# A change to a kernel

A Trainium2 kernel in raw Bass. Each change is traced through the code before it is run; then its result is given, and at the end why.

## The inputs

From the reference program:

~~~python
D_MODEL = 1024
BATCH = 1
SEQ = 1024
DEPTH = 2
GRID_W = 64
CTX_LEN = 256
N_HEADS = 8
N_KV_HEADS = 2
HEAD_DIM = 64
GROUP = N_HEADS // N_KV_HEADS
ATTN_W = N_HEADS * HEAD_DIM
KV_W = N_KV_HEADS * HEAD_DIM
SHORT_W = 512
SHORT_K = 3
CONF_W = 512
CONF_K = 31
N_BRANCH = 3
Q_BLOCK = 128
ROPE_THETA = 10000.0
RMS_EPS = 1e-6
LN_EPS = 1e-5
SPLIT_SIZES = (ATTN_W, KV_W, KV_W, ATTN_W,
               SHORT_W, SHORT_W, SHORT_W, SHORT_W,
               CONF_W, CONF_W, CONF_W,
               N_BRANCH * D_MODEL)
D_IN = sum(SPLIT_SIZES)
K_LO = ATTN_W
V_HI = ATTN_W + 2 * KV_W
kernel_name = "hybrid_gqa_shortconv_conformer_dit_block"
_drawn_inputs = setup_inputs
def setup_inputs(seed: int = 0) -> dict:
    key = jax.random.key(seed)
    ks = jax.random.split(key, 24)
    f32 = jnp.float32
    beta = (8.0 * DEPTH) ** -0.25
    def nrm(k, shape, scale):
        return jax.random.normal(k, shape, f32) * scale
    return {
        "x": nrm(ks[0], (BATCH, SEQ, D_MODEL), 1.0),
        "c": nrm(ks[1], (BATCH, D_MODEL), 1.0),
        "ctx": nrm(ks[2], (BATCH, CTX_LEN, D_MODEL), 1.0),
        "c_ctx": nrm(ks[3], (D_MODEL,), 1.0),
        "w_mod": nrm(ks[4], (DEPTH, D_MODEL, 3 * D_MODEL), D_MODEL ** -0.5),
        "b_mod": nrm(ks[5], (DEPTH, 3 * D_MODEL), 0.02),
        "w_in": nrm(ks[6], (DEPTH, D_MODEL, D_IN), D_MODEL ** -0.5),
        "q_gain": 1.0 + nrm(ks[7], (DEPTH, HEAD_DIM), 0.02),
        "k_gain": 1.0 + nrm(ks[8], (DEPTH, HEAD_DIM), 0.02),
        "w_proj_attn": nrm(ks[9], (DEPTH, ATTN_W, D_MODEL), beta * ATTN_W ** -0.5),
        "w_short_conv": nrm(ks[10], (DEPTH, SHORT_K, SHORT_W), SHORT_K ** -0.5),
        "w_proj_short": nrm(ks[11], (DEPTH, SHORT_W, D_MODEL), beta * SHORT_W ** -0.5),
        "w_conf_dw": nrm(ks[12], (DEPTH, CONF_K, CONF_W), CONF_K ** -0.5),
        "b_conf_dw": nrm(ks[13], (DEPTH, CONF_W), 0.02),
        "conf_ln_g": 1.0 + nrm(ks[14], (DEPTH, CONF_W), 0.02),
        "conf_ln_b": nrm(ks[15], (DEPTH, CONF_W), 0.02),
        "w_proj_conf": nrm(ks[16], (DEPTH, CONF_W, D_MODEL), beta * CONF_W ** -0.5),
        "b_proj_conf": nrm(ks[17], (DEPTH, D_MODEL), 0.02),
        "w_out": nrm(ks[18], (DEPTH, D_MODEL, D_MODEL), beta * D_MODEL ** -0.5),
        "post_ln_g": 1.0 + nrm(ks[19], (DEPTH, D_MODEL), 0.02),
        "post_ln_b": nrm(ks[20], (DEPTH, D_MODEL), 0.02),
    }
def setup_inputs(seed=0):
    import zlib
    import numpy as np
    out = dict(_drawn_inputs(seed))
    spreads = {}
    factors = {'ctx': 8.0,
     'c_ctx': 6.027,
     'b_mod': 6.147,
     'q_gain': 8.0,
     'k_gain': 8.0,
     'b_conf_dw': 8.0,
     'conf_ln_g': 58.661,
     'conf_ln_b': 53.441,
     'b_proj_conf': 35.364}
    for name, (base, spread) in spreads.items():
        noise = np.random.default_rng([zlib.crc32(name.encode()), seed]).standard_normal(out[name].shape)
        drawn = base * np.exp(spread * noise) if base else spread * noise
        out[name] = __import__('jax').numpy.asarray(drawn.astype(out[name].dtype))
    for name, factor in factors.items():
        out[name] = (out[name] * factor).astype(out[name].dtype)
    return out
~~~

## The kernel

This version passes the check below. Parts that the changes do not touch are left out, as marked.

~~~python
from contextlib import ExitStack
import numpy as np
import concourse.bass as bass
from concourse import mybir
F32 = mybir.dt.float32
F32R = mybir.dt.float32r
ACT = mybir.ActivationFunctionType
ALU = mybir.AluOpType
AX_X = mybir.AxisListType.X
P = 128
D = 1024
KD = D // P
LAT, CTX = 1024, 256
TALL = LAT + CTX
NTOK = TALL // P
DEPTH = 2
GRID_W = 64
HD = 64
NKV = 2
W3 = 512
KW = W3 // P
SHORT_K, CONF_K = 3, 31
SPAD, CPAD = SHORT_K // 2, CONF_K // 2
ALPHA = (2.0 * DEPTH) ** 0.25
# ... lines 25 to 28 left out
TL = [TALL] + [LAT] * (DEPTH - 1)
# ... lines 30 to 41 left out
I_QKV, I_G, I_ZA, I_CONF, I_SHORT, I_ZC, I_M, I_OUT, NJ = 0, 6, 30, 34, 42, 58, 62, 86, 102
N_PRE = 8
J0 = [0, NJ + N_PRE]
GRP = 512
V_PG, V_PB, V_BPC, V_CG, V_CB, V_BDW = 0, 8, 16, 24, 28, 32
V_WS = 36
V_WC = V_WS + KW * SHORT_K
V_BM = V_WC + KW * CONF_K
# ... lines 50 to 57 stand in the diff
PT0 = (1024, 3072)
S0 = 1536
O0 = 3584
TAPS = [t for t in range(CONF_K) if t != CPAD]
N_TAP = KW * len(TAPS)
TAPS_CONF, TAPS_SH, TAPS_SB = 12, 8, 10
def chunks(n):
    return [(c, min(512, n - c)) for c in range(0, n, 512)]
def segs(T):
# ... lines 67 to 79 stand in the diff
    return [(n + i, c, m) for i, (c, m) in enumerate(op_cols(l, op))]
def last_piece(l, op):
    return pieces(l, op)[-1][0]
def qkv_width(l, i):
    return TALL if i in (0, 5) else TL[l]
def wide(i):
    return W3 if I_M <= i < I_OUT else D
# ... lines 87 to 89 left out
def is_kept(n):
    l, i = tile_of(n)
    return l == DEPTH - 1 and i >= I_OUT + KD
# ... lines 93 to 97 left out
def gate_chunks(l):
    return [(g, c, m) for g in range(N_G) for c, m in chunks(TL[l]) if l == 0 or g < N_G - N_PRE or c >= GRP]
# ... lines 100 to 106 left out
def att_units(l):
    u = [(t, g, 0, NTOK) for t in range(LAT // P) for g in range(NKV)]
    if TL[l] > LAT:
# ... lines 110 to 153 left out
def fill_table(l):
# ... lines 155 to 160 left out
    for key, n in points:
        want += 512 * n
        first = at
# ... lines 164 to 176 left out
class Steps:
    def __init__(self, eng, sem):
        self.eng, self.sem, self.n = eng, sem, 0
    def done(self, ins):
        ins.then_inc(self.sem, 1)
        self.n += 1
        self.eng.wait_ge(self.sem, self.n)
def build(nc, hT_in, cvec, wmod, w8, w4, vecs, gains, rope, ident_in, outT):
    with ExitStack() as ctx:
# ... lines 186 to 200 left out
        HALF = KD * B5
        Uh = at("Uh", [P, KD, TALL], F32R, rU)
        Ul = at("Ul", [P, KD, TALL], F32R, rU + HALF)
        ACC = [at(f"ACC{l}", [P, KD, t], F32, rU) for l, t in enumerate(TL)]
        Mh = [at(f"Mh{l}", [P, KD, t], F32R, rU) for l, t in enumerate(TL)]
        YAh = [at(f"YAh{l}", [P, KW, t], F32R, rU + HALF) for l, t in enumerate(TL)]
        YAl = [at(f"YAl{l}", [P, KW, t], F32R, rU + HALF + KW * t * 4) for l, t in enumerate(TL)]
        Ml = [at(f"Ml{l}", [P, KD, t], F32R, rU + HALF) for l, t in enumerate(TL)]
# ... lines 209 to 219 left out
        stgP = [at(f"stgP{i}", [P, GRP], F32, rY + 4 * B5 + i * 2048) for i in range(N_PRE)]
        wmB = [at(f"wmB{i}", [P, D], F32, rY + i * 4096) for i in range(KD)]
        qo = at("qo", [P, NTOK, W3], F32, rX)
        cosT = [at("cosT0", [P, TALL], F32, rX), at("cosT1", [P, TALL], F32, rE + 2 * EW * 4)]
        sinT = [at("sinT0", [P, TALL], F32, rX + B5), at("sinT1", [P, TALL], F32, rE + 3 * EW * 4)]
        kT = at("kT", [P, NKV, TALL], F32R, rX + 20480)
        Vt = at("Vt", [P, NTOK, NKV, P], F32R, rX + 30720)
# ... lines 227 to 232 stand in the diff
        qd = [at(f"qd{i}", [P, 4, 2, HD], F32, rE + 4096 + i * 2048) for i in range(2)]
        qTh = [at(f"qTh{i}", [P, 512], F32R, rE + 8192 + i * 2048) for i in range(2)]
        qTl = [at(f"qTl{i}", [P, 512], F32R, rE + 12288 + i * 2048) for i in range(2)]
        ob = at("ob", [P, 512], F32, rE + 16384)
        PTh = [at(f"PTh{i}", [P, 512], F32R, rE + 18432 + i * 2048) for i in range(3)]
# ... lines 238 to 244 left out
        okh = [at(f"okh{i}", [P, D], F32R, o) for i, o in enumerate(keep)]
        okl = [at(f"okl{i}", [P, D], F32R, o + 4096) for i, o in enumerate(keep)]
        def split_of(n):
            l, i = tile_of(n)
            j = (i - I_OUT) % KD
            if l == DEPTH - 1 and i >= I_OUT and j < len(keep):
# ... lines 251 to 262 left out
        vec = small("vec", [P, DEPTH, NV])
# ... lines 264 to 266 left out
        mod = small("mod", [P, DEPTH, 3 * KD, 2])
# ... lines 268 to 277 left out
        hT1 = nc.dram_tensor("hT1", [KD, P, TALL], F32, kind="Internal").ap()
# ... lines 279 to 309 left out
        s_mean = sem("ln_mean")
# ... lines 311 to 356 left out
        s_csum = sem("ln_sum")
        s_dev = sem("ln_deviation")
        s_lsq = sem("ln_square")
        s_std = sem("ln_std")
        s_norm = sem("ln_normalised")
# ... lines 362 to 364 left out
        s_hst = sem("h_stored")
        s_outst = sem("out_stored")
# ... lines 367 to 375 left out
        def _(sp):
            def load(n):
# ... lines 378 to 385 left out
                if n >= 2:
                    sp.wait_ge(wsplit[n % 2], n // 2 * 2)
                sp.dma_start(wraw[n % 2][:, :w], src).then_inc(wland[n % 2], 16)
            sp.dma_start(craw[:], cvec).then_inc(s_c, 16)
            sp.dma_start(ident[:], ident_in).then_inc(s_c, 16)
            sp.dma_start(vec[:], vecs).then_inc(s_c, 16)
            for k in range(KD):
                sp.dma_start(wmA[k][:], wmod[0, k][:, :2 * D]).then_inc(s_wm[k], 16)
            load(0)
            for j in range(KD):
                sp.dma_start(hL[j][:], hT_in[j]).then_inc(s_hin[j], 16)
            load(1)
            sp.dma_start(cosT[0][:], rope[0]).then_inc(s_rope, 16)
            sp.dma_start(sinT[0][:], rope[1]).then_inc(s_rope, 16)
            sp.dma_start(gain[:], gains[0]).then_inc(s_gain, 16)
            for l in range(DEPTH):
                j0 = J0[l]
                T = TL[l]
                for i in range(2, I_CONF):
                    load(j0 + i)
                    if l > 0 and i == 2:
                        for t, d in enumerate((0, 1, 4, 5)):
                            sp.wait_ge(s_norm, 20 * l)
                            sp.dma_start(e[d][:, :TALL], tabs[t]).then_inc(s_tabl, 16)
                def load_mod(turn, ks):
                    a, part = ((0, 2), (1, 0), (1, 1), (1, 2))[turn]
                    if turn > 0:
                        sp.wait_ge(s_wmu, KD * (turn + 1))
                    for k in ks:
                        sp.dma_start(wmB[k][:], wmod[a, k][:, part * D:(part + 1) * D]).then_inc(s_wmb, 16)
                if l == 0:
                    wait_job(sp, I_ZA)
                for i in range(KW):
# ... lines 419 to 421 left out
                    sp.wait_ge(s_yaf, KW * l + i + 1)
                    sp.dma_start(yAd[i][:, :T], e[2 + i % 2][:, :T]).then_inc(s_yast[i % 2], 16)
                if l + 1 < DEPTH:
                    for p in range(2):
                        sp.wait_ge(s_yast[p], 8 * KW * (l + 1))
                    sp.wait_ge(s_tab, 4)
                    sp.dma_start(cosT[1][:], rope[0]).then_inc(s_rope, 16)
                    sp.dma_start(sinT[1][:], rope[1]).then_inc(s_rope, 16)
                    sp.dma_start(gain[:], gains[l + 1]).then_inc(s_gain, 16)
# ... lines 431 to 434 left out
                def load_gate(q):
                    if q < 2:
                        sp.wait_ge(s_yb, KW * (l + 1))
                    else:
                        sp.wait_ge(s_gp, N_G * l + q - 1)
                    sp.dma_start(e[2 + q % 2][:, :T], graw[q][:, :T]).then_inc(s_gl[q % 2], 16)
                def load_ya(i):
                    if i < 2:
                        sp.wait_ge(s_lacc, 20 * l + KW)
                        for p in range(2):
                            sp.wait_ge(s_yast[p], 8 * KW * (l + 1))
                    else:
                        sp.wait_ge(s_ya, KW * l + i - 1)
                    sp.dma_start(e[i % 2][:, :T], yAd[i][:, :T]).then_inc(s_yal[i % 2], 16)
# ... lines 449 to 456 left out
                        load_ya(0)
                        load_ya(1)
                    if q in (5, 6):
                        load_ya(q - 3)
# ... lines 461 to 468 stand in the diff
                        if j >= 2:
                            sp.wait_ge(s_z, KD * (2 * l + g) + j - 1)
                        elif g == 0:
                            sp.wait_ge(s_gp, N_G * (l + 1) - 1 + j)
                        sp.dma_start(e[2 + j % 2][:, c0:c0 + w], src[j][:, c0:c0 + w]).then_inc(s_hin[j], 16)
# ... lines 474 to 480 stand in the diff
                l, i = tile_of(n)
                w, par, nh = wide(i), n % 2, n // 2
                hi, lo = split_of(n)
                pool.wait_ge(wland[par], nh * 16 + 16)
                if l == DEPTH - 1 and i >= I_OUT:
                    wait_job(pool, J0[l] + (I_M if i < I_OUT + 2 else I_OUT) - 1)
# ... lines 487 to 491 left out
                for a in range(2):
# ... lines 493 to 495 left out
                    nc.gpsimd.tensor_tensor(lo[:, s], wraw[par][:, s],
                                            hi[:, s].bitcast(F32), ALU.subtract).then_inc(wsplit[par], 1)
            def table(turn, g, dst, tab):
                pool.wait_ge(s_rope, 32 * (turn + 1))
                pool.wait_ge(s_gain, 16 * (turn + 1))
                nc.gpsimd.tensor_tensor(
                    dst[:, :TALL].rearrange("p (t c) -> p t c", c=P),
                    tab[:].rearrange("p (t c) -> p t c", c=P),
                    gain[:, g:g + 1, :].broadcast_to([P, NTOK, P]), ALU.mult).then_inc(s_tab, 1)
# ... lines 505 to 511 left out
            for l in range(DEPTH):
                j0 = J0[l]
                T = TL[l]
# ... lines 515 to 584 left out
        def _(pe):
# ... lines 586 to 595 left out
            def job(n, T, hi, lo, before_k=None, c0=0):
                K = wide(tile_of(n)[1]) // P
                par = n % 2
                if jobs_of(n) > 1:
                    pe.wait_ge(sfree[par], jobs_of(n) - 1)
                for k in range(K):
                    if k % (K // 2) == 0 and not is_kept(n):
                        pe.wait_ge(wsplit[par], n // 2 * 2 + k // (K // 2) + 1)
                    if before_k is not None:
                        before_k(k)
                    ins = products(n, T, k, hi, lo, k == 0, k == K - 1, c0=c0)
                ins.then_inc(mm[par], 1)
# ... lines 608 to 640 left out
            def stat(l, op, src, which=(0, 1, 2)):
                for f, c, n in [p for i, p in enumerate(pieces(l, op)) if i in which]:
                    piece_wait(f)
                    mmul(tbank(f, n), ones[:], src[:, c:c + n], start=True, stop=True).then_inc(t_done, 1)
# ... lines 645 to 667 left out
            for l in range(DEPTH):
# ... lines 669 to 811 left out
                for i in range(I_ZA, I_CONF + 1):
                    job(j0 + i, T, Uh, Ul)
                for i in range(I_CONF + 1, I_ZC):
# ... lines 815 to 820 left out
                    job(j0 + i, T, Uh, Ul)
                job(j0 + I_ZC, T, Uh, Ul)
                job(j0 + I_ZC + 1, T, Uh, Ul)
                job(j0 + I_ZC + 2, T, Uh, Ul)
                if l == 0:
                    pe.wait_ge(s_mod, 5)
                def mean_inside(k):
                    if k in (2, 3, 5):
                        pe.wait_ge(s_csum, 6 * l + 1)
                        stat(l, O_CMEAN, e[4], ((2, 3, 5).index(k),))
                job(j0 + I_ZC + 3, T, Uh, Ul, mean_inside)
                def var_inside(k):
                    if k >= 1:
                        pe.wait_ge(s_csum, 6 * l + 2)
                        stat(l, O_CVAR, e[5], (k - 1,))
                for q in range(N_G):
                    before = None
                    if q == 0:
                        pe.wait_ge(s_yb, KW * (l + 1))
                    if q == 2:
                        before = var_inside
                    if q == 8:
                        before = lambda k: pe.wait_ge(s_ya, KW * l + k + 1)
# ... lines 844 to 869 stand in the diff
                    for i in range(N_PRE):
                        for r in range(24):
                            if (i, r) == (0, 12):
                                last_mean()
                            gate_matmul(J0[l + 1] - N_PRE + i, chunk_base(l + 1) - N_PRE + i, r, 0, GRP)
                        if i == 3:
                            pe.wait_ge(s_csum, 6 * l + 6)
# ... lines 877 to 886 stand in the diff
                    ins.then_inc(t_done, 1)
        @block.scalar
        def _(act):
            fn = nc.scalar.activation
            act.wait_ge(s_c, 48)
            act.wait_ge(s_ones, 4)
            fn(csilu[:, :, 0:2], craw[:], ACT.Silu).then_inc(s_csilu, 1)
            def u_high_float(l, j, src, dst, c0, w):
                for a, m, who in segs(TALL):
                    lo, hi = max(a, c0), min(a + m, c0 + w)
                    if lo < hi:
                        ins = fn(dst[:, lo:hi], src[:, lo - c0:hi - c0], ACT.Identity,
                                 scale=mod[:, l, KD + j, who:who + 1], bias=mod[:, l, j, who:who + 1])
                ins.then_inc(s_um[0], 1)
            act.wait_ge(s_mod, 1)
            for j in range(KD):
                if j % 2 == 0:
                    act.wait_ge(s_hin[j], 16)
                    u_high_float(0, j, hL[j], hL[j], 0, TALL)
                act.wait_ge(s_um[j % 2], j // 2 + 1)
                fn(Uh[:, j, :], hL[j][:], ACT.Copy).then_inc(s_ufp, 1)
            for l in range(DEPTH):
                j0 = J0[l]
                T = TL[l]
                xb = chunk_base(l)
                def evac(n):
# ... lines 913 to 916 left out
                    fn(fc[n % 2][:, :Tn], slot(n % 2, Tn), ACT.Copy).then_inc(sfree[n % 2], 1)
                    wait_slot(act, j0 + n)
                    act.sem_inc(s_fc, 1)
                def copy_pieces(op, dst, scale=1.0):
                    for f, c, n in pieces(l, op):
                        act.wait_ge(t_done, f + 1)
                        fn(dst[:, c:c + n], tbank(f, n), ACT.Copy, scale=scale).then_inc(t_free[f % 2], 1)
                    wait_piece(act, f)
                def square(op):
# ... lines 926 to 931 left out
                    fn(sq[:, :Tn], raw[i % 2][:, :Tn], ACT.Square).then_inc(s_sq, 1)
                def k_hi(g):
                    for f, c, n in pieces(l, O_KT0 + g):
                        act.wait_ge(t_done, f + 1)
                        fn(kT[:, g, c:c + n], tbank(f, n), ACT.Copy).then_inc(s_khi, 1)
# ... lines 937 to 941 left out
                def gate_out(key):
                    for chunk in done_chunks(l, key):
# ... lines 944 to 949 left out
                        fn(stg[x % 2][:, :m], PS[:, FB[x % 2]:FB[x % 2] + m], ACT.Copy).then_inc(f_free, 1)
# ... lines 951 to 957 left out
                if l > 0:
                    act.wait_ge(s_hst, 16 * 2 * KD)
# ... lines 960 to 972 left out
                def q_hi(un):
                    bank, n = PT[l, "q", un, 0]
                    act.wait_ge(pt_done[bank], n + 1)
                    fn(qTh[un % 2][:], PS[:, PT0[bank]:PT0[bank] + 512], ACT.Copy,
                       scale=HD ** -0.5).then_inc(pt_hi[bank], 1)
# ... lines 978 to 984 left out
                def o_copy(un):
                    act.wait_ge(s_pv, ub + un + 1)
                    fn(ob[HD:P], PS[HD:P, O0:O0 + 512], ACT.Copy).then_inc(s_oc, 1)
# ... lines 988 to 999 left out
                for step, (un, kt) in enumerate(steps_of(l)):
# ... lines 1001 to 1003 left out
                    fn(PTh[(sb + step) % 3][:], PS[:, PT0[bank]:PT0[bank] + 512], ACT.Copy).then_inc(pt_hi[bank], 1)
# ... lines 1005 to 1024 left out
                for i in range(KW):
# ... lines 1026 to 1028 left out
                    fn(e[4 + i % 2][:, :T], slot(i % 2, T), ACT.Silu).then_inc(sfree[i % 2], 1)
# ... lines 1030 to 1034 left out
                for i in range(KW):
# ... lines 1036 to 1038 left out
                    fn(e[0][:, :T], slot(0, T), ACT.Sigmoid).then_inc(sfree[0], 1)
# ... lines 1040 to 1045 left out
                for i in range(KW):
# ... lines 1047 to 1049 left out
                    fn(e[0][:, :T], slot(0, T), ACT.Copy).then_inc(sfree[0], 1)
# ... lines 1051 to 1053 left out
                    fn(e[4][:, :T], slot(0, T), ACT.Silu).then_inc(sfree[0], 1)
                    act.wait_ge(s_ybf, KW * l + i + 1)
                    fn(Yh[:, i, :T], e[3][:, :T], ACT.Copy).then_inc(s_ybh, 1)
                def silu_z(i):
# ... lines 1058 to 1060 left out
                    fn(hc[:, i, :T], slot(i % 2, T), ACT.Silu).then_inc(sfree[i % 2], 1)
                def squares(first, srcs):
                    for n, s in enumerate(srcs):
                        act.wait_ge(s_dev, first + n + 1)
                        if n >= 2:
                            act.wait_ge(s_lacc, first + n - 1)
                        fn(e[n % 2][:, :T], s, ACT.Square).then_inc(s_lsq, 1)
                def mean(op, nt):
                    copy_pieces(op, e[4], float(KD) / nt)
                    act.sem_inc(s_mean, 1)
                def root(op, nt):
                    for f, c, n in pieces(l, op):
                        act.wait_ge(t_done, f + 1)
                        fn(e[4][:, c:c + n], tbank(f, n), ACT.Sqrt, scale=float(KD) / nt,
                           bias=eps[:]).then_inc(t_free[f % 2], 1)
                    wait_piece(act, f)
                    act.sem_inc(s_std, 1)
# ... lines 1078 to 1083 left out
                def attn_hi(i):
                    act.wait_ge(s_yal[i % 2], 16 * (2 * l + i // 2 + 1))
                    fn(YAh[l][:, i, :T], e[i % 2][:, :T], ACT.Copy).then_inc(s_yah, 1)
                def conf_act(i):
                    act.wait_ge(s_norm, 20 * l + i + 1)
                    fn(cv[:, i, :T], cv[:, i, :T], ACT.Silu, scale=vec[:, l, V_CG + i:V_CG + i + 1],
                       bias=vec[:, l, V_CB + i:V_CB + i + 1]).then_inc(s_hact, 1)
                def conf_hi(i):
                    wait_job(act, j0 + I_M + 7)
                    act.wait_ge(s_ycf, KW * l + i + 1)
                    fn(Yh[:, i, :T], cv[:, i, :T], ACT.Copy).then_inc(s_ych, 1)
                def merged_hi(j):
                    act.wait_ge(s_mgf, KD * l + j + 1)
                    fn(Mh[l][:, j, :T], e[4 + j % 2][:, :T], ACT.Copy).then_inc(s_mgh, 1)
                wait_job(act, j0 + I_ZC + 3)
                for q in range(N_G):
                    act.wait_ge(s_gl[q % 2], 16 * (N_G // 2 * l + q // 2 + 1))
                    fn(e[2 + q % 2][:, :T], e[2 + q % 2][:, :T], ACT.Sigmoid).then_inc(s_sg, 1)
                    if q == 2:
                        root(O_CVAR, KW)
# ... lines 1104 to 1115 left out
                nxt = l + 1 < DEPTH
                if l == 0:
                    act.wait_ge(s_mod, 5)
                def scaled(g, j):
                    n = j0 + I_OUT + g * KD + j
                    c0, w = group(l, g)
                    wait_job(act, n)
                    if j >= 2:
                        act.wait_ge(s_z, KD * (2 * l + g) + j - 1)
                    for a, m, who in segs(T):
                        lo, hi = max(a, c0), min(a + m, c0 + w)
                        if lo < hi:
                            ins = fn(e[j % 2][:, lo:hi], PS[:, SLOT[n % 2] + lo - c0:SLOT[n % 2] + hi - c0], ACT.Copy,
                                     scale=mod[:, l, 2 * KD + j, who:who + 1])
                    ins.then_inc(sfree[n % 2], 1)
                def group_squares(g, js):
                    c0, w = group(l, g)
                    first = 20 * l + KW + KD * g
                    for j in js:
# ... lines 1135 to 1160 stand in the diff
                def early_gate(i):
                    x = chunk_base(l + 1) - N_PRE + i
                    act.wait_ge(f_done, x + 1)
                    fn(stgP[i][:], PS[:, FB[x % 2]:FB[x % 2] + GRP], ACT.Copy).then_inc(f_free, 1)
                    act.wait_ge(f_free, x + 1)
                    act.dma_start(graw[N_G - N_PRE + i][:, :GRP], stgP[i][:]).then_inc(s_pst, 16)
                for j in range(KD):
                    scaled(0, j)
                mean(O_OMEAN[0], KD)
                group_squares(0, range(4))
                scaled(1, 0)
                group_squares(0, range(4, KD))
                scaled(1, 1)
                if nxt:
                    root(O_OVAR[0], KD)
                    scaled(1, 2)
                    next_u(0, 0)
                    next_u(0, 1)
                    scaled(1, 3)
                    next_u(0, 2)
                    next_u(0, 3)
                    for j in range(4, KD):
                        scaled(1, j)
                    mean(O_OMEAN[1], KD)
                    group_squares(1, range(2))
                    early_gate(0)
                    group_squares(1, range(2, 5))
                    early_gate(1)
                    group_squares(1, range(5, KD))
                    early_gate(2)
                    root(O_OVAR[1], KD)
# ... lines 1192 to 1194 left out
                    early_gate(5)
                    next_u(1, 1)
                    early_gate(6)
                    early_gate(7)
                    next_u(1, 2)
# ... lines 1200 to 1225 stand in the diff
            tt, stt, ts = nc.vector.tensor_tensor, nc.vector.scalar_tensor_tensor, nc.vector.tensor_scalar
            def mod_row(row, bank, turn):
                dve.wait_ge(s_wmu, KD * turn)
                nc.vector.tensor_copy(row[:], PS[:, bank:bank + 512]).then_inc(s_modrow, 1)
            def bias_of(l, part, n):
                return vec[:, l, V_BM + KD * part:V_BM + KD * part + 4 * n].rearrange(
                    "p (q m w) -> p q m w", m=4, w=1).broadcast_to([P, n, 4, 2])
            def mod_col(turn):
# ... lines 1234 to 1237 left out
                st.done(tt(x, cols[:, 0, :, :, 0:2], bias_of(l, part, 2), ALU.add))
                ins = tt(x, cols[:, 1, :, :, 0:2], x, ALU.add)
                if part == 1:
                    st.done(ins)
                    x = mod[:, l, KD:2 * KD]
                    ins = ts(x, x, 1.0, None, ALU.add)
# ... lines 1244 to 1247 left out
            st.done(tt(mod[:, 0, 0:2 * KD].rearrange("p (q m) w -> p q m w", m=4), cols[:, :, :, 0:2],
                       bias_of(0, 0, 4), ALU.add))
            ts(mod[:, 0, KD:2 * KD], mod[:, 0, KD:2 * KD], 1.0, None, ALU.add).then_inc(s_mod, 1)
            def u_low_float(l, j, src, dst, c0, w):
                for a, m, who in segs(TALL):
                    lo, hi = max(a, c0), min(a + m, c0 + w)
                    if lo < hi:
                        ins = ts(dst[:, lo:hi], src[:, lo - c0:hi - c0], mod[:, l, KD + j, who:who + 1],
                                 mod[:, l, j, who:who + 1], ALU.mult, ALU.add)
                ins.then_inc(s_um[1], 1)
            dve.wait_ge(s_mod, 1)
            for j in range(KD):
                if j % 2 == 0:
                    dve.wait_ge(s_hin[j + 1], 16)
                    u_low_float(0, j + 1, hL[j + 1], hL[j + 1], 0, TALL)
                dve.wait_ge(s_ufp, j + 1)
                tt(Ul[:, j, :], hL[j][:], Uh[:, j, :].bitcast(F32), ALU.subtract).then_inc(s_u, 1)
            for l in range(DEPTH):
                j0 = J0[l]
                T = TL[l]
                def mean_square(n, Tn):
                    H2 = 2 * Tn // P
                    dve.wait_ge(s_sq, 5 * l + n + 1)
                    st.done(nc.vector.reduce_sum(ss[:, :H2], sq[:, :Tn].rearrange("p (h d) -> p h d", d=HD), AX_X))
                    ts(ms[:, n % 2, :H2], ss[:, :H2], 1.0 / HD, RMS_EPS, ALU.mult, ALU.add).then_inc(s_ms, 1)
                def normed(n, Tn, A, B, dst):
                    H2 = 2 * Tn // P
                    dve.wait_ge(s_rstd, 5 * l + n + 1)
                    tt(qn[:, :Tn].rearrange("p (h d) -> p h d", d=HD),
                       raw[n % 2][:, :Tn].rearrange("p (h d) -> p h d", d=HD),
                       rstd[:, n % 2, :H2].rearrange("p (h o) -> p h o", o=1).broadcast_to([P, H2, HD]),
                       ALU.mult).then_inc(s_rawfree, 1)
# ... lines 1280 to 1296 left out
                def q_out(i):
                    def f(Tn):
                        tt(qo[:, :Tn // P, i * P:(i + 1) * P], qa[:, :Tn].rearrange("p (t c) -> p t c", c=P),
                           qb[:, :Tn].rearrange("p (t c) -> p t c", c=P), ALU.add).then_inc(s_q, 1)
                    return f
                def k_lo(g):
                    for i, (f, c, n) in enumerate(pieces(l, O_KT0 + g)):
                        dve.wait_ge(s_khi, 6 * l + 3 * g + i + 1)
                        tt(kT[HD:P, g, c:c + n], tbank(f, n)[HD:P], kT[HD:P, g, c:c + n].bitcast(F32),
                           ALU.subtract).then_inc(t_free[f % 2], 1)
                    wait_piece(dve, f)
                    dve.sem_inc(s_kv, 1)
                def v_lo(which):
                    for i in which:
                        f, c, n = pieces(l, O_V)[i]
                        dve.wait_ge(s_vhi, 3 * l + i + 1)
                        tt(Vt[:, c // P:(c + n) // P, :, HD:P].rearrange("p t g d -> p (t g) d"),
                           tbank(f, n).rearrange("p (h d) -> p h d", d=HD),
                           Vt[:, c // P:(c + n) // P, :, 0:HD].rearrange("p t g d -> p (t g) d").bitcast(F32),
                           ALU.subtract).then_inc(t_free[f % 2], 1)
# ... lines 1317 to 1322 left out
                if l > 0:
                    dve.wait_ge(s_hst, 16 * 2 * KD)
# ... lines 1325 to 1334 left out
                def q_lo(un):
                    bank, n = PT[l, "q", un, 0]
                    dve.wait_ge(pt_hi[bank], n + 1)
                    stt(qTl[un % 2][:], PS[:, PT0[bank]:PT0[bank] + 512], HD ** -0.5, qTh[un % 2][:].bitcast(F32),
                        ALU.mult, ALU.subtract).then_inc(pt_free[bank], 1)
# ... lines 1340 to 1345 left out
                def norm(un, h):
# ... lines 1347 to 1352 left out
                    ts(p, p, r, None, ALU.mult).then_inc(s_pn, 1)
# ... lines 1354 to 1371 left out
                for step, (un, kt) in enumerate(steps_of(l)):
# ... lines 1373 to 1376 left out
                    tt(PTl[b][:], PS[:, PT0[bank]:PT0[bank] + 512], PTh[b][:].bitcast(F32),
                       ALU.subtract).then_inc(pt_free[bank], 1)
# ... lines 1379 to 1392 left out
                for i in range(KW):
# ... lines 1394 to 1396 left out
                    tt(e[2 + i % 2][:, :T].rearrange("p (t c) -> p t c", c=P), qo[:, :T // P, i * P:(i + 1) * P],
                       e[4 + i % 2][:, :T].rearrange("p (t c) -> p t c", c=P), ALU.mult).then_inc(s_yaf, 1)
# ... lines 1399 to 1412 left out
                dve.wait_ge(s_pad, sum(len(segs(t)) + 1 for t in TL[:l + 1]))
# ... lines 1414 to 1436 left out
                for i in range(KW):
# ... lines 1438 to 1459 left out
                    tt(e[3][:, :T], e[2][:, :T], e[4][:, :T], ALU.mult).then_inc(s_ybf, 1)
                    conv_taps(TAPS_SB)
                    dve.wait_ge(s_ybh, KW * l + i + 1)
                    tt(Yl[:, i, :T], e[3][:, :T], Yh[:, i, :T].bitcast(F32), ALU.subtract).then_inc(s_yb, 1)
                def inverse_std(k, c0, w):
                    dve.wait_ge(s_std, k + 1)
                    st.done(nc.vector.reciprocal(e[4][:, c0:c0 + w], e[4][:, c0:c0 + w]))
                def add_square(j, first, c0, w):
                    dve.wait_ge(s_lsq, first + j + 1)
                    total, x = e[5][:, c0:c0 + w], e[j % 2][:, c0:c0 + w]
                    if j == 0:
                        nc.vector.tensor_copy(total, x).then_inc(s_lacc, 1)
                    else:
                        dve.wait_ge(s_lacc, first + j)
                        tt(total, total, x, ALU.add).then_inc(s_lacc, 1)
# ... lines 1475 to 1477 left out
                dve.sem_inc(s_csum, 1)
                dve.wait_ge(s_mean, 3 * l + 1)
                for i in range(KW):
                    tt(cv[:, i, :T], cv[:, i, :T], e[4][:, :T], ALU.subtract).then_inc(s_dev, 1)
# ... lines 1482 to 1485 left out
                dve.sem_inc(s_csum, 1)
                def conf_norm(i):
                    tt(cv[:, i, :T], cv[:, i, :T], e[4][:, :T], ALU.mult).then_inc(s_norm, 1)
                def conf_out(i):
                    dve.wait_ge(s_hact, KW * l + i + 1)
                    wait_slot(dve, j0 + I_ZC + i)
                    tt(cv[:, i, :T], cv[:, i, :T], hc[:, i, :T], ALU.mult).then_inc(s_ycf, 1)
                def attn_lo(i):
                    dve.wait_ge(s_yah, KW * l + i + 1)
                    tt(YAl[l][:, i, :T], e[i % 2][:, :T], YAh[l][:, i, :T].bitcast(F32), ALU.subtract).then_inc(s_ya, 1)
                def conf_lo(i):
                    dve.wait_ge(s_ych, KW * l + i + 1)
                    tt(Yl[:, i, :T], cv[:, i, :T], Yh[:, i, :T].bitcast(F32), ALU.subtract).then_inc(s_yc, 1)
                def merged_lo(j):
                    dve.wait_ge(s_mgh, KD * l + j + 1)
                    tt(Ml[l][:, j, :T], e[4 + j % 2][:, :T], Mh[l][:, j, :T].bitcast(F32), ALU.subtract).then_inc(s_mg, 1)
                for q in range(N_G):
# ... lines 1503 to 1506 left out
                    if q == KD:
                        dve.wait_ge(s_norm, 20 * l + KW)
                    y, gate, tmp = slot(n % 2, T), e[2 + q % 2][:, :T], e[4 + q % 2][:, :T]
                    if branch == 0:
                        tt(ACC[l][:, j, :T], y, gate, ALU.mult).then_inc(sfree[n % 2], 1)
                    elif branch == 1:
                        tt(tmp, y, gate, ALU.mult).then_inc(sfree[n % 2], 1)
                    else:
                        if j >= 2:
                            dve.wait_ge(s_mg, KD * l + j - 1)
                        stt(tmp, y, vec[:, l, V_BPC + j:V_BPC + j + 1], gate, ALU.add, ALU.mult).then_inc(sfree[n % 2], 1)
                    wait_slot(dve, n)
                    dve.sem_inc(s_gp, 1)
                    if branch == 1:
                        st.done(tt(ACC[l][:, j, :T], ACC[l][:, j, :T], tmp, ALU.add))
                    elif branch == 2:
                        tt(tmp, ACC[l][:, j, :T], tmp, ALU.add).then_inc(s_mgf, 1)
                    if q == 2:
                        inverse_std(3 * l, 0, T)
# ... lines 1526 to 1537 left out
                        merged_lo(q - 17)
                merged_lo(KD - 1)
                nxt = l + 1 < DEPTH
                def z_sum(g, j):
                    c0, w = group(l, g)
# ... lines 1543 to 1563 stand in the diff
                        add_square(j, first, c0, w)
                        dve.wait_ge(s_lacc, first + KD)
                        dve.sem_inc(s_csum, 1)
# ... lines 1567 to 1579 stand in the diff
                           ALU.subtract).then_inc(s_u, 1)
                for j in range(KD):
                    z_sum(0, j)
                dve.wait_ge(s_mean, 3 * l + 2)
                deviations(0, range(4))
                z_sum(1, 0)
                deviations(0, range(4, KD))
                z_sum(1, 1)
                if nxt:
                    inverse_std(3 * l + 1, *group(l, 0))
                    normalised(0, range(4))
                    z_sum(1, 2)
                    next_u(0, 0)
                    next_u(0, 1)
                    normalised(0, range(4, KD))
                    z_sum(1, 3)
                    next_u(0, 2)
# ... lines 1597 to 1628 stand in the diff
def _cols(v):
    return v.reshape(-1, P).T
def _rope():
    q = HD // 4
    freqs = (10000.0 ** (-np.arange(q, dtype=np.float32) / q)).astype(np.float32)
# ... lines 1634 to 1642 left out
def kernel(**inputs):
# ... lines 1644 to 1647 left out
    for l in range(DEPTH):
# ... lines 1649 to 1663 left out
    feed = {
        "hT_in": hT,
        "cvec": np.stack([_cols(a["c"][0]), _cols(a["c_ctx"])], 2),
        "wmod": a["w_mod"].reshape(DEPTH, KD, P, 3 * D),
# ... lines 1668 to 1677 left out
    args.append(nc.dram_tensor("outT", (KD, P, LAT), F32, kind="ExternalOutput").ap())
# ... lines 1679 to 1681 left out
~~~

## The check

Each version is built for the chip and then run in the instruction-level simulator with its race detector on. The run must end, and the outputs must be finite and agree with the reference within bounds. A version can fail by a data race, a semaphore race, a deadlock, NaN or inf, wrong values, a read of memory that it has not written, or a refusal by the build. The simulator fills memory that was never written with NaN and refuses most reads of bytes that still belong to an earlier tile. The race detector takes semaphore waits and drains, with what follows from them, as order. Queue order serves between TensorE's matmuls and transposes, except in the row-tile case below; on another engine it does not order a compute instruction's write after an earlier compute instruction's read, whatever the distance. It also counts as data races, when nothing orders them, two engines on one PSUM bank and 32-partition quadrant, reads included; two matmuls from different row tiles of one tiling mode into one bank and quadrant; and two Pool instructions in which different Q7 cores both read or both write the same 16 partitions, the cores being counted from each operand's start partition. A wait on an engine's compute instruction covers its earlier compute instructions. Most reads of SBUF or PSUM bytes last written under another tensor's name are refused, padding included.

## Change 1, to the kernel above

~~~diff
--- before.py
+++ after.py
@@ -50,8 +50,8 @@
 NV = V_BM + 3 * KD
 O_K, O_Q0, O_KT0, O_KT1, O_Q1, O_Q2, O_Q3, O_V = range(8)
 QKV_OPS = (O_K, O_Q0, O_Q1, O_Q2, O_Q3, O_V)
-O_CMEAN, O_CVAR, N_OPS = 8, 9, 14
-O_OMEAN, O_OVAR = (10, 12), (11, 13)
+O_CMEAN, O_CVAR, N_OPS = 8, 9, 16
+O_OMEAN, O_OVAR = (10, 12, 14), (11, 13, 15)
 SLOT = (0, 1536)
 TB = (3072, 3584)
 FB = (0, 512)
@@ -67,13 +67,15 @@
     return [(0, LAT, 0)] + ([(LAT, CTX, 1)] if T > LAT else [])
 def op_width(l, op):
     return TALL if l == 0 or op in (O_K, O_V, O_KT0, O_KT1) else LAT
+def groups(l):
+    rest = [(GRP, TL[l] - GRP)] if l + 1 < DEPTH else [(GRP, 256), (GRP + 256, 256)]
+    return [(0, GRP)] + rest
 def group(l, g):
-    return (0, GRP) if g == 0 else (GRP, TL[l] - GRP)
+    return groups(l)[g]
 def op_cols(l, op):
-    for g in range(2):
+    for g in range(3):
         if op in (O_OMEAN[g], O_OVAR[g]):
-            c0, w = group(l, g)
-            return [(c0 + c, m) for c, m in chunks(w)]
+            return [(c0 + c, m) for c0, w in groups(l)[g:g + 1] for c, m in chunks(w)]
     return chunks(op_width(l, op))
 def pieces(l, op):
     n = sum(len(op_cols(a, b)) for a in range(DEPTH) for b in range(N_OPS) if (a, b) < (l, op))
@@ -227,6 +229,9 @@
         hc = at("hc", [P, KW, HCW], F32, rX)
         cv = at("cv", [P, KW, TALL], F32, rX + 21248)
         Z = [at("Z0", [P, KD, GRP], F32, rX), at("Z1", [P, KD, TALL - GRP], F32, rX + KD * GRP * 4)]
+        def zt(l, g, j):
+            c0, w = group(l, g)
+            return Z[0][:, j, :w] if g == 0 else Z[1][:, j, c0 - GRP:c0 - GRP + w]
         e = [at(f"e{i}", [P, EW], F32, rE + i * EW * 4) for i in range(6)]
         kd = at("kd", [P, NTOK, NKV, 2, HD], F32, rE + 2 * EW * 4)
         stg = [at(f"stg{i}", [P, 512], F32, rE + i * 2048) for i in range(2)]
@@ -461,8 +466,7 @@
                 src = hT_in if l == 0 else hT1
                 if l > 0:
                     sp.wait_ge(s_hst, 16 * 2 * KD)
-                for g in range(2):
-                    c0, w = group(l, g)
+                for g, (c0, w) in enumerate(groups(l)):
                     for j in range(KD):
                         if not is_kept(j0 + I_OUT + g * KD + j):
                             load(j0 + I_OUT + g * KD + j)
@@ -474,7 +478,7 @@
                 if l + 1 < DEPTH:
                     for n in range(j0 + NJ, J0[l + 1] + 2):
                         load(n)
-            sp.wait_ge(s_outst, 16 * 2 * KD)
+            sp.wait_ge(s_outst, 16 * 3 * KD)
         @block.gpsimd
         def _(pool):
             def split(n):
@@ -844,26 +848,25 @@
                     if q == 16:
                         before = lambda k: pe.wait_ge(s_yc, KW * l + k + 1)
                     job(j0 + I_M + q, T, *((YAh[l], YAl[l]) if q // 8 == 1 else (Yh, Yl)), before)
-                def sums_inside(mean_job, var_job, j):
+                def sums_inside(places, g, j):
                     def hook(k):
-                        if (j, k) == mean_job:
-                            pe.wait_ge(s_csum, 6 * l + 3)
-                            stat(l, O_OMEAN[0], e[4])
-                        if (j, k) == var_job:
-                            pe.wait_ge(s_csum, 6 * l + 4)
-                            stat(l, O_OVAR[0], e[5])
+                        for x, var in places.get((g, j, k), ()):
+                            pe.wait_ge(s_csum, 6 * l + 3 + 2 * x + var)
+                            stat(l, (O_OVAR if var else O_OMEAN)[x], e[4 + var])
                     return hook
                 nxt = l + 1 < DEPTH
                 c0, w = group(l, 0)
                 job(j0 + I_OUT, w, Mh[l], Ml[l], lambda k: pe.wait_ge(s_mg, KD * l + k + 1))
                 for j in range(1, KD):
                     job(j0 + I_OUT + j, w, Mh[l], Ml[l])
-                c0, w = group(l, 1)
-                for j in range(KD):
-                    job(j0 + I_OUT + KD + j, w, Mh[l], Ml[l], sums_inside((0, 3), (2, 1) if nxt else (3, 1), j), c0)
+                places = {(1, 0, 3): [(0, 0)], (1, 2, 1): [(0, 1)]} if nxt else {
+                    (1, 1, 2): [(0, 0)], (2, 0, 4): [(0, 1)], (2, 1, 4): [(1, 0)], (2, 6, 4): [(1, 1)]}
+                for g, (c0, w) in list(enumerate(groups(l)))[1:]:
+                    for j in range(KD):
+                        job(j0 + I_OUT + g * KD + j, w, Mh[l], Ml[l], sums_inside(places, g, j), c0)
                 def last_mean():
-                    pe.wait_ge(s_csum, 6 * l + 5)
-                    stat(l, O_OMEAN[1], e[4])
+                    pe.wait_ge(s_csum, 6 * l + 3 + 2 * g)
+                    stat(l, O_OMEAN[g], e[4])
                 if nxt:
                     wait_slot(pe, j0 + NJ - 2)
                     pe.wait_ge(s_u, 2 * KD)
@@ -877,10 +880,10 @@
                             stat(l, O_OVAR[1], e[5])
                 else:
                     last_mean()
-                    (f, c, n), = pieces(l, O_OVAR[1])
+                    (f, c, n), = pieces(l, O_OVAR[g])
                     piece_wait(f)
                     for j in range(KD):
-                        pe.wait_ge(s_lsq, 20 * l + KW + KD + j + 1)
+                        pe.wait_ge(s_lsq, 20 * l + KW + KD * g + j + 1)
                         ins = mmul(tbank(f, n), ones[:], e[j % 4][:, c:c + n], start=(j == 0), stop=(j == KD - 1))
                         if j < KD - 4:
                             ins.then_inc(s_lacc, 1)
@@ -1135,26 +1138,26 @@
                         act.wait_ge(s_dev, first + j + 1)
                         if j >= 2:
                             act.wait_ge(s_lacc, first + j - 1)
-                        fn(e[j % 2][:, c0:c0 + w], Z[g][:, j, :w], ACT.Square).then_inc(s_lsq, 1)
+                        fn(e[j % 2][:, c0:c0 + w], zt(l, g, j), ACT.Square).then_inc(s_lsq, 1)
                 def new_h(g, js):
                     c0, w = group(l, g)
                     done = KD * (2 * l + g)
                     for j in js:
                         act.wait_ge(s_norm, 20 * l + KW + KD * g + j + 1)
-                        fn(Z[g][:, j, :w], Z[g][:, j, :w], ACT.Identity, scale=vec[:, l, V_PG + j:V_PG + j + 1],
+                        fn(zt(l, g, j), zt(l, g, j), ACT.Identity, scale=vec[:, l, V_PG + j:V_PG + j + 1],
                            bias=vec[:, l, V_PB + j:V_PB + j + 1]).then_inc(s_hn, 1)
                     for j in js:
                         act.wait_ge(s_hn, done + j + 1)
                         if nxt:
-                            act.dma_start(hT1[j][:, c0:c0 + w], Z[g][:, j, :w]).then_inc(s_hst, 16)
+                            act.dma_start(hT1[j][:, c0:c0 + w], zt(l, g, j)).then_inc(s_hst, 16)
                         else:
-                            act.dma_start(outT[j][:, c0:c0 + w], Z[g][:, j, :w]).then_inc(s_outst, 16)
+                            act.dma_start(outT[j][:, c0:c0 + w], zt(l, g, j)).then_inc(s_outst, 16)
                 def next_u(g, p):
                     c0, w = group(l, g)
                     new_h(g, (2 * p, 2 * p + 1))
                     if p > 0:
                         act.wait_ge(s_u, KD * (1 + g) + 2 * p - 1)
-                    u_high_float(l + 1, 2 * p, Z[g][:, 2 * p, :], e[2], c0, w)
+                    u_high_float(l + 1, 2 * p, zt(l, g, 2 * p), e[2], c0, w)
                     for j in (2 * p, 2 * p + 1):
                         act.wait_ge(s_um[j % 2], KD // 2 * (1 + g) + p + 1)
                         fn(Uh[:, j, c0:c0 + w], e[2 + j % 2][:, c0:c0 + w], ACT.Copy).then_inc(s_ufp, 1)
@@ -1200,26 +1203,38 @@
                     next_u(1, 3)
                     act.wait_ge(s_pst, 16 * N_PRE)
                 else:
-                    scaled(1, 2)
+                    for j in range(2, 4):
+                        scaled(1, j)
                     root(O_OVAR[0], KD)
-                    scaled(1, 3)
-                    scaled(1, 4)
+                    for j in range(4, 6):
+                        scaled(1, j)
                     new_h(0, range(4))
-                    scaled(1, 5)
-                    new_h(0, range(4, KD))
                     for j in range(6, KD):
                         scaled(1, j)
+                    new_h(0, range(4, KD))
                     mean(O_OMEAN[1], KD)
-                    c0, w = group(l, 1)
-                    first = 20 * l + KW + KD
+                    group_squares(1, range(4))
+                    scaled(2, 0)
+                    scaled(2, 1)
+                    group_squares(1, range(4, KD))
+                    for j in range(2, 6):
+                        scaled(2, j)
+                    root(O_OVAR[1], KD)
+                    scaled(2, 6)
+                    scaled(2, 7)
+                    new_h(1, range(4))
+                    mean(O_OMEAN[2], KD)
+                    c0, w = group(l, 2)
+                    first = 20 * l + KW + 2 * KD
                     for j in range(KD):
                         act.wait_ge(s_dev, first + j + 1)
                         if j >= 4:
                             act.wait_ge(s_lacc, first + j - 3)
-                        fn(e[j % 4][:, c0:c0 + w], Z[1][:, j, :w], ACT.Square).then_inc(s_lsq, 1)
-                    root(O_OVAR[1], KD)
-                    new_h(1, range(0, 4))
+                        fn(e[j % 4][:, c0:c0 + w], zt(l, 2, j), ACT.Square).then_inc(s_lsq, 1)
                     new_h(1, range(4, KD))
+                    root(O_OVAR[2], KD)
+                    new_h(2, range(0, 4))
+                    new_h(2, range(4, KD))
         @block.vector
         def _(dve):
             st = Steps(dve, c_dve)
@@ -1543,21 +1558,21 @@
                     done = KD * (2 * l + g)
                     wait_slot(dve, j0 + I_OUT + g * KD + j)
                     dve.wait_ge(s_hin[j], 16 * (2 * l + g + 2))
-                    stt(Z[g][:, j, :w], e[2 + j % 2][:, c0:c0 + w], ALPHA, e[j % 2][:, c0:c0 + w], ALU.mult,
+                    stt(zt(l, g, j), e[2 + j % 2][:, c0:c0 + w], ALPHA, e[j % 2][:, c0:c0 + w], ALU.mult,
                         ALU.add).then_inc(s_z, 1)
                     dve.wait_ge(s_z, done + j + 1)
                     total = e[4][:, c0:c0 + w]
                     if j == 1:
-                        st.done(tt(total, Z[g][:, 0, :w], Z[g][:, 1, :w], ALU.add))
+                        st.done(tt(total, zt(l, g, 0), zt(l, g, 1), ALU.add))
                     elif j > 1:
-                        st.done(tt(total, total, Z[g][:, j, :w], ALU.add))
+                        st.done(tt(total, total, zt(l, g, j), ALU.add))
                     if j == KD - 1:
                         dve.sem_inc(s_csum, 1)
                 def deviations(g, js):
                     c0, w = group(l, g)
                     first = 20 * l + KW + KD * g
                     for j in js:
-                        tt(Z[g][:, j, :w], Z[g][:, j, :w], e[4][:, c0:c0 + w], ALU.subtract).then_inc(s_dev, 1)
+                        tt(zt(l, g, j), zt(l, g, j), e[4][:, c0:c0 + w], ALU.subtract).then_inc(s_dev, 1)
                         if j >= 1:
                             add_square(j - 1, first, c0, w)
                     if j == KD - 1:
@@ -1567,13 +1582,13 @@
                 def normalised(g, js):
                     c0, w = group(l, g)
                     for j in js:
-                        tt(Z[g][:, j, :w], Z[g][:, j, :w], e[4][:, c0:c0 + w], ALU.mult).then_inc(s_norm, 1)
+                        tt(zt(l, g, j), zt(l, g, j), e[4][:, c0:c0 + w], ALU.mult).then_inc(s_norm, 1)
                 def next_u(g, p):
                     c0, w = group(l, g)
                     dve.wait_ge(s_hn, KD * (2 * l + g) + 2 * p + 2)
                     if p > 0:
                         dve.wait_ge(s_u, KD * (1 + g) + 2 * p)
-                    u_low_float(l + 1, 2 * p + 1, Z[g][:, 2 * p + 1, :], e[3], c0, w)
+                    u_low_float(l + 1, 2 * p + 1, zt(l, g, 2 * p + 1), e[3], c0, w)
                     for j in (2 * p, 2 * p + 1):
                         dve.wait_ge(s_ufp, KD * (1 + g) + j + 1)
                         tt(Ul[:, j, c0:c0 + w], e[2 + j % 2][:, c0:c0 + w], Uh[:, j, c0:c0 + w].bitcast(F32),
@@ -1597,32 +1612,43 @@
                     next_u(0, 3)
                     for j in range(4, KD):
                         z_sum(1, j)
-                else:
-                    z_sum(1, 2)
-                    inverse_std(3 * l + 1, *group(l, 0))
-                    z_sum(1, 3)
-                    normalised(0, range(4))
-                    z_sum(1, 4)
-                    normalised(0, range(4, KD))
-                    for j in range(5, KD):
-                        z_sum(1, j)
-                dve.wait_ge(s_mean, 3 * l + 3)
-                if nxt:
+                    dve.wait_ge(s_mean, 3 * l + 3)
                     deviations(1, range(KD))
-                else:
-                    c0, w = group(l, 1)
-                    for j in range(KD):
-                        tt(Z[1][:, j, :w], Z[1][:, j, :w], e[4][:, c0:c0 + w], ALU.subtract).then_inc(s_dev, 1)
-                    dve.wait_ge(s_dev, 20 * l + KW + 2 * KD)
-                inverse_std(3 * l + 2, *group(l, 1))
-                if nxt:
+                    inverse_std(3 * l + 2, *group(l, 1))
                     normalised(1, range(2))
                     for p in range(4):
                         if p < 3:
                             normalised(1, (2 * p + 2, 2 * p + 3))
                         next_u(1, p)
                 else:
-                    normalised(1, range(KD))
+                    z_sum(1, 2)
+                    z_sum(1, 3)
+                    inverse_std(3 * l + 1, *group(l, 0))
+                    z_sum(1, 4)
+                    z_sum(1, 5)
+                    normalised(0, range(4))
+                    z_sum(1, 6)
+                    z_sum(1, 7)
+                    normalised(0, range(4, KD))
+                    dve.wait_ge(s_mean, 3 * l + 3)
+                    deviations(1, range(4))
+                    z_sum(2, 0)
+                    z_sum(2, 1)
+                    deviations(1, range(4, KD))
+                    for j in range(2, 6):
+                        z_sum(2, j)
+                    inverse_std(3 * l + 2, *group(l, 1))
+                    z_sum(2, 6)
+                    z_sum(2, 7)
+                    normalised(1, range(4))
+                    dve.wait_ge(s_mean, 3 * l + 4)
+                    c0, w = group(l, 2)
+                    for j in range(KD):
+                        tt(zt(l, 2, j), zt(l, 2, j), e[4][:, c0:c0 + w], ALU.subtract).then_inc(s_dev, 1)
+                    normalised(1, range(4, KD))
+                    dve.wait_ge(s_dev, 20 * l + KW + 3 * KD)
+                    inverse_std(3 * l + 3, *group(l, 2))
+                    normalised(2, range(KD))
 def _tiles(w):
     K, N = w.shape
     return np.ascontiguousarray(w.reshape(K // P, P, N // P, P).transpose(2, 1, 0, 3)).reshape(N // P, P, K)
~~~

### Trace

1. The diff, hunk by hunk.
- Constants: `N_OPS` becomes 16, and `O_OMEAN`/`O_OVAR` gain ops 14 and 15.
- `groups(l)`: layer 0 keeps (0,512),(512,768). Layer 1 gets (0,512),(512,256),(768,256). `op_cols` follows.
- `zt(l,g,j)`: views of `Z[0]` and `Z[1]`.
- SP: z loads over three groups; final `s_outst` wait 16*3*8.
- PE: hook table `places`, a third set of eight jobs, `last_mean` and the last variance indexed by `g`.
- ACT: `zt` everywhere and a new layer-1 sequence of `scaled`, `root`, `new_h`, `group_squares`.
- DVE: `zt` and a new layer-1 sequence of `z_sum`, `deviations`, `inverse_std`, `normalised`.

2. Piece numbers. Does layer 0 shift? `groups(0)[2:3]` is empty, so ops 14 and 15 add no piece in layer 0. Layer 1 has one piece each for mean0, var0, mean1, var1, mean2, var2, in op order. PE issues them in that order at (1,1,2), (2,0,4), (2,1,4), (2,6,4), then the tail. Numbers and bank alternation agree.

3. `zt` bounds. For l=1, g=2: c0-GRP = 256, so columns 256:512 of `Z[1]`, which is 768 wide. Group 1 takes 0:256. They are disjoint and inside. For l=0, g=1 the view is 0:768, as before.

4. Load counts. `s_hin[j]` holds 16 after the initial load, then 32 and 48 in layer 0, then 64, 80, 96. `dve.wait_ge(s_hin[j], 16 * (2 * l + g + 2))` asks 64, 80, 96. The loads for j<2 of group 2 wait on no `s_z`, but they write `e[2]`/`e[3]` columns 768:1024, which group 1 does not touch. The older gate readers of those columns are covered by group 0's `s_gp` waits (47 and 48) earlier on SP.

5. Sum counts. `s_csum` is 6 after layer 0. Layer 1: conformer 7 and 8, z0 sum 9, dev0 10, z1 sum 11, dev1 12, z2 sum 13. The hook asks 6+3+2x+var = 9, 10, 11, 12, and `last_mean` asks 6+3+4 = 13 with `g` = 2 left from the loop. In layer 0 `g` = 1 gives 5, as before.

6. Other counters in layer 1. `first` for group 2 is 20+4+16 = 40. `s_lacc` reaches 24 after the conformer part, 32 after group 0 and 40 after group 1, and PE then adds four. ACT's j=4 asks 41, PE's j=0 increment. `s_lsq` is asked at 20+4+16+j+1 = 41 onward. `s_mean` is asked at 5, 6, 7 and `s_std` at 5, 6, 7; each has one increment per `mean` or `root`. `s_outst` gets 24 DMAs of 16 = 384.

7. Now the order of work in layer 1. A job waits `pe.wait_ge(sfree[par], jobs_of(n) - 1)`. There are two slots, `SLOT = (0, 1536)`, selected by `n % 2`. The body of `jobs_of` is left out, but job n overwrites the slot of job n-2, so a kernel that passes must hold it until n-2's reader has released it. For output jobs the only release is in `scaled`: `ins.then_inc(sfree[n % 2], 1)`, on ACT.

8. First trips. ACT runs `scaled(0,0..7)`, then `mean(O_OMEAN[0], KD)`. That needs mean0, placed at (1,1,2). Job (1,1) needs `scaled(0,7)`, which is done, and `s_csum` 9 from `z_sum(0,7)`. Is this closed? Yes: PE issues mean0 and ACT proceeds.

9. ACT then runs `group_squares(0, range(4))`, `scaled(1,0)`, `group_squares(0, range(4, KD))`, `scaled(1,1)`. DVE runs `deviations(0, range(4))`, `z_sum(1,0)`, `deviations(0, range(4, KD))`, `z_sum(1,1)`. The square at j=4 waits `s_lacc` first+3, which `add_square(2)` gives inside the first half. DVE reaches `s_csum` 10. No cycle here.

10. Middle trip. ACT: `for j in range(2, 4): scaled(1, j)`. `scaled(1,2)` needs `z_sum(1,0)` and job (1,2); `scaled(1,3)` needs `z_sum(1,1)` and job (1,3). Both jobs can run, as their slots were freed by `scaled(1,0)` and `scaled(1,1)`. Next on ACT is `root(O_OVAR[0], KD)`, which does `act.wait_ge(t_done, f + 1)` for the var0 piece.

11. Where does PE issue var0? The non-`nxt` table says `(2, 0, 4): [(0, 1)]`: group 2, job 0, k=4. The hook keys on `(g, j, k)` with `g` the loop's group, so it is not inside any group 1 job.

12. How far can PE go while ACT stands at that root? Job (1,4) uses the slot freed by `scaled(1,2)`, and job (1,5) the one freed by `scaled(1,3)`. Job (1,6) needs the slot of (1,4), released by `scaled(1,4)`. ACT has that behind the root: `for j in range(4, 6): scaled(1, j)` follows it. PE stops at (1,6), three jobs short of k=4 of (2,0).

13. Could another engine break the wait? DVE does `z_sum(1,2)`, `z_sum(1,3)`, then `inverse_std(3 * l + 1, ...)`, which waits `s_std` 5 from that same root. It never increments `sfree` in the output phase. Could `t_done` reach f+1 by another piece? mean0 is f, one short of it; mean1 is behind (2,1). ACT is a strict FIFO by the Trainium skill's PSUM page, so `scaled(1,4)` cannot pass the root. PE's reordering only pulls weight loads ahead; per the TensorE page matmuls stay in program order.

14. Comparison with the removed order: var0 sat in job (1,3) at k=1 and the root came after `scaled(1,2)`. Job (1,3) needs only `scaled(1,1)`, so that closed. With the new root after `scaled(1,3)`, the last reachable job is (1,5).

15. Remaining placements. mean1 at (2,1,4) needs `scaled(1,7)`, which ACT runs before `mean(O_OMEAN[1])`. var1 at (2,6,4) needs `scaled(2,4)`, and its root follows `scaled(2,5)`. Both would close. Only var0 is out of reach.

16. Kept weights: jobs 212 to 219 use `(i - I_OUT) % KD`, so `okh[j]` would repeat if `tile_of` covers them. `tile_of` is left out, so nothing is concluded from it.

17. Weighing: the counts, bounds and column ranges agree, and no race shows before layer 1's output phase. The cycle ACT root(var0) → PE job (2,0) → PE job (1,6) → ACT `scaled(1,4)` → ACT root(var0) exists on every schedule. The forecast is a deadlock.

Verdict before the run: it deadlocks (chance of passing: 3 in 100).

### Result

The version deadlocked.

~~~text
DeadlockException: Deadlock detected!
simulate(): machine quiescent with 42 timeline(s) still parked — deadlock:
  core 0 I-17664: parked on SemWait { wait: SyncWait { sync_type: semaphore, id: 124, ant_name: Some("slot_free0"), wait_mode: sem_ge_imm, wait_value: Some(77), wait_reg: None }, receive_overhead_ns: 29 }
  core 0 I-17
~~~

## Trying a fix

Step 17 names this cycle, and steps 11 and 12 its lines. The stopped job (1,6) is 210, even, which matches `slot_free0`; 77 rests on the left-out `jobs_of`, and the message is cut. The repair must issue var0 by job (1,5); (1,4,4) does.

~~~diff
--- before.py
+++ after.py
@@ -861,5 +861,5 @@
                     job(j0 + I_OUT + j, w, Mh[l], Ml[l])
                 places = {(1, 0, 3): [(0, 0)], (1, 2, 1): [(0, 1)]} if nxt else {
-                    (1, 1, 2): [(0, 0)], (2, 0, 4): [(0, 1)], (2, 1, 4): [(1, 0)], (2, 6, 4): [(1, 1)]}
+                    (1, 1, 2): [(0, 0)], (1, 4, 4): [(0, 1)], (2, 1, 4): [(1, 0)], (2, 6, 4): [(1, 1)]}
                 for g, (c0, w) in list(enumerate(groups(l)))[1:]:
                     for j in range(KD):
~~~

Job (1,4) needs only `scaled(1,2)`, which precedes the root. Its hook waits for `s_csum` 10; DVE reaches that after `deviations(0, range(4, KD))`, which needs no job later than (1,0). Piece order and counts stay. The mean1, var1 and tail waits also close. The remaining risk is a hidden fault in left-out code, chiefly `tile_of` for jobs 212 to 219 or the kept weights; a pass is likely. Chance of passing: 85 in 100.

The patched version passed the check.

The run confirms that the wait closes with var0 in `(1, 4, 4)`; the patched version was not run on a chip. It cures the cycle, adds no wait, and gives up only var0's place in group 2. "Must" holds only while the root stays after `scaled(1, 3)`. "no job later than (1,0)" is false: `dve.wait_ge(s_mean, 3 * l + 2)` needs mean0, issued in job (1,1), still before (1,4).

## Why change 1 failed

A sum whose reader stands ahead of slot releases in the same queue must be issued by a job that the earlier releases allow. The rule comes from the code's waits, with ACT's strict FIFO and TensorE's program order of matmuls, which the Trainium skill's PSUM page gives. Before the change, var0 in job (1,3) depended on a release ahead of its root. A chip would hang too; not run.

The trace in hindsight. Steps 10 to 13 decided it, and step 17 names the cycle; the message, which is cut, shows a wait on `slot_free0` that fits it. A slip: step 12, "PE stops at (1,6), three jobs short of k=4 of (2,0)". From (1,6), job (2,0) is two jobs on; it is three on from (1,5), the last job that PE completes. The conclusion does not depend on it.

Step 7 inferred the slot wait from the left-out `jobs_of`; the message supports it through `slot_free0`. Step 16 left open the kept weights of jobs 212 to 219; the patched version runs those jobs too, which settles the doubt for the simulator. Step 15 found the other placements closed, and the passing run bears that out.

To carry over. When a reduction is issued inside a matmul job and its reader sits in the one queue that frees the job slots, count how many jobs the frees before that reader allow: with n slots freed in job order, the host job must be at most n past the last one freed before the reader.
